# A change to a kernel

A Trainium2 kernel in raw Bass. Each change is traced through the code before it is run; then its result is given, and at the end why.

## The inputs

From the reference program:

~~~python
D_MODEL = 2048
BATCH = 1
SEQ = 256
DEPTH = 1
HEAD_DIM = 128
N_HEADS = D_MODEL // HEAD_DIM
N_HEADS_SB = N_HEADS // 2
N_HEADS_DIL = N_HEADS - N_HEADS_SB
D_SB = N_HEADS_SB * HEAD_DIM
D_DIL = N_HEADS_DIL * HEAD_DIM
QKV_WIDTH = 3 * (D_SB + D_DIL)
DILATED_BRANCHES = ((128, 1), (512, 4), (2048, 16))
QUERY_BLOCK = 128
D_FF = 5504
CONV_WIDTH = 3
ROPE_THETA = 10000.0
RMS_EPS = 1e-6
MIX_WIDTH = D_MODEL
LRU_WIDTH = MIX_WIDTH // 2
GMLP_WIDTH = MIX_WIDTH - LRU_WIDTH
IN_WIDTH = 2 * LRU_WIDTH + 2 * GMLP_WIDTH
LRU_HEADS = 8
LRU_HEAD_DIM = LRU_WIDTH // LRU_HEADS
CONV_WIDTH_2 = 4
CONV_LEFT = 2
LRU_C = 8.0
GMLP_HEADS = 8
GMLP_HEAD_DIM = GMLP_WIDTH // GMLP_HEADS
CHUNK = 128
PEER_HEADS = 8
PEER_KEYS = 128
PEER_EXPERTS = PEER_KEYS * PEER_KEYS
PEER_TOPK = 16
PEER_QDIM = 256
PEER_HALF = PEER_QDIM // 2
PEER_BLOCK = 128
EPS = 1e-6
_drawn_inputs = setup_inputs
def setup_inputs(seed=0):
    out = dict(first_inputs(seed))
    for name, value in second_inputs(seed + 1).items():
        if name != "x":
            out[name + "_2"] = value
    return out
def setup_inputs(seed=0):
    import zlib
    import numpy as np
    out = dict(_drawn_inputs(seed))
    spreads = {}
    factors = {'mix_norm_g_2': 3.428,
     'lru_b_a_2': 32.302,
     'lru_b_x_2': 8.0,
     'gmlp_ln_g_2': 35.243,
     'gmlp_ln_b_2': 38.586,
     'ffn_norm_g_2': 30.168,
     'final_norm_g_2': 8.019,
     'conv_b_2': 2.908,
     'gmlp_b_s_2': 3.747}
    for name, (base, spread) in spreads.items():
        noise = np.random.default_rng([zlib.crc32(name.encode()), seed]).standard_normal(out[name].shape)
        drawn = base * np.exp(spread * noise) if base else spread * noise
        out[name] = __import__('jax').numpy.asarray(drawn.astype(out[name].dtype))
    for name, factor in factors.items():
        out[name] = (out[name] * factor).astype(out[name].dtype)
    return out
~~~

## The kernel

This version passes the check below. Parts that the changes do not touch are left out, as marked.

~~~python
import concourse.bass as bass
from concourse import mybir
import numpy as np
F32 = mybir.dt.float32
F32R = mybir.dt.float32r
U32 = mybir.dt.uint32
F16 = mybir.dt.float16
ALU = mybir.AluOpType
ACT = mybir.ActivationFunctionType
# ... lines 10 to 15 stand in the diff
EPS = 1e-6
SCALE = 128 ** -0.5
NEG = -1e30
KB = 1024
BASE = 16512
NR, NQ, LA = 3, 8, 4
RANGES = [(0, 43), (43, 86), (86, 128)]
NI = 43
# ... lines 24 to 35 left out
P_Q = P_WO2 + 4 * 16
P_U, P_VV = [], []
# ... lines 38 to 44 left out
def on_pool(u):
    g = 2 * u
    if P_IN <= g < P_WO2:
# ... lines 48 to 61 stand in the diff
    return slice(fb * 512, (fb + 1) * 512)
class Mat:
    def __init__(self, at, name, kb, n=KC):
        self.h = at(name + "h", kb, [128, n, T], F32R)
        self.l = at(name + "l", kb + n, [128, n, T], F32R)
def build(nc, A, out):
    sems = {}
    def S(name):
        if name not in sems:
            sems[name] = nc.alloc_semaphore("s_" + name)
        return sems[name]
    def at(name, kb, shape, dt=F32):
        return nc.alloc_sbuf_tensor_at(name, shape, dt, offset=BASE + int(kb * KB))
    RA, RB, RC = 78, 110, 142
    x = at("x", 0, [128, 2, D])
    raw = [at(f"raw{i}", 16 + 8 * i, [128, 4, 512]) for i in range(NR)]
    hiR = at("hiR", 40, [128, NQ, 512], F32R)
    loR = at("loR", 56, [128, NQ, 512], F32R)
    ident = at("ident", 72, [128, 128])
# ... lines 81 to 85 left out
    st = at("st", 75.5, [128, 256])
    eps, one = cst[:, 0:1], cst[:, 1:2]
    XA, XB = Mat(at, "XA", RA), Mat(at, "XB", RB)
    bank = [nc.alloc_psum_tensor(f"ps{i}", [128, 512], F32) for i in range(8)]
# ... lines 90 to 122 left out
    guT = at("guT", RA + KC + 8, [128, 8, T])
    xp = [at(f"xp{i}", RC + 36 + 1.0625 * i, [128, 260]) for i in range(8)]
    lR = [at(f"lR{i}", RC + 44.5 + 9 * i, [128, 2, T]) for i in range(2)]
    lI = [at(f"lI{i}", RC + 46.5 + 9 * i, [128, 2, T]) for i in range(2)]
    lT = [at(f"lT{i}", RC + 48.5 + 9 * i, [128, 2, T]) for i in range(2)]
# ... lines 128 to 146 stand in the diff
    sc = [at(f"sc{i}", o + 16 + i, [128, 2, 128]) for i in range(2)]
    sc2 = [at(f"sc2{i}", o + 18 + i, [128, 2, 128]) for i in range(2)]
    cand = [at(f"cand{i}", o + 20 + i, [128, 16, 16]) for i in range(2)]
    v16 = [at(f"v16{i}", o + 22 + i / 8, [128, 2, 16]) for i in range(2)]
    bs_ = at("bs_", o + 22.25, [128, 2, 8, 16])
    ixu = at("ixu", o + 23.25, [128, 2, 2, 8, 16], U32)
    pos = at("pos", o + 25.25, [128, 2, 8, 16], U32)
# ... lines 154 to 159 stand in the diff
    for name, n in (("w_in_v", 16), ("w_in_qk", 32), ("w_out", 16), ("w_up", 86), ("w_down", 43), ("w_gv", 8),
                    ("w_in2", 24), ("w_out2", 16), ("w_q", 16)):
        tiles += [A[name][i] for i in range(n)]
    for a, b in RANGES:
        tiles += [A["u"][i] for i in range(a, b)] + [A["v"][i] for i in range(a, b)]
# ... lines 165 to 174 left out
    def split_hi(e, g):
# ... lines 176 to 180 left out
        if g >= NQ:
            e.wait_ge(S("piece"), g - NQ + 2)
        e.copy(hiR[:, r:r + 2, :], raw[n % NR][:, q:q + 2, :]).then_inc(S("hi"), 1)
    def split_lo(e, g, pool=False):
# ... lines 185 to 187 left out
        e.wait_ge(S("hi"), g // 2 + 1)
        e.tensor_tensor(loR[:, r:r + 2, :], raw[n % NR][:, q:q + 2, :], hiR[:, r:r + 2, :].bitcast(F32),
                        ALU.subtract).then_inc(S("lo_pool" if pool else "lo_dve"), 1)
    def wait_piece(e, g):
        if on_pool(g // 2):
# ... lines 193 to 207 stand in the diff
        hi, lo = hiR[:, g % NQ, :], loR[:, g % NQ, :]
        for tb in range(2):
            ah_, al_ = xh[:, half(tb)], xl[:, half(tb)]
            e.matmul(dsts[tb], ah_, hi, start=first, stop=False)
            e.matmul(dsts[tb], ah_, lo, start=False, stop=False)
            m = e.matmul(dsts[tb], al_, hi, start=False, stop=last)
        m.then_inc(S("piece"), 1)
# ... lines 215 to 221 left out
    def dve_norm_scale(e, i, q):
        if q == 0:
            e.wait_ge(S(norm_load[i][0]), norm_load[i][1])
        for tb in range(2):
            e.scalar_tensor_tensor(norm_tmp[i][:, tb, quarter(q)], x[:, tb, quarter(q)], norm_rs[i][:, tb:tb + 1],
                                   norm_gain[i][:, quarter(q)], ALU.mult, ALU.mult).then_inc(S("ntmp"), 1)
    def pe_norm_turn(e, i, q):
        for tb in range(2):
            e.wait_ge(S("ntmp"), 8 * i + 2 * q + tb + 1)
# ... lines 231 to 238 left out
        for tb in range(2):
# ... lines 240 to 242 left out
    def dve_norm_lo(e, i, q):
        for tb in range(2):
            e.wait_ge(S("nhi"), 8 * i + 2 * q + tb + 1)
            e.tensor_tensor(norm_to[i].l[:, 4 * q:4 * q + 4, half(tb)],
                            bank[norm_bank(q, tb)][:, :].rearrange("p (k t) -> p k t", k=4),
                            norm_to[i].h[:, 4 * q:4 * q + 4, half(tb)].bitcast(F32),
                            ALU.subtract).then_inc(S("nlo"), 1)
# ... lines 250 to 255 left out
    def act_root(e, n, ss):
        e.activation(ss[:, 2:4], ss[:, 0:2], ACT.Sqrt, bias=eps, scale=1.0 / D).then_inc(S("sqrt"), 1)
# ... lines 258 to 261 left out
    def dve_sum_parts(e, n, col):
        e.reduce_sum(st[:, col + 8:col + 10], st[:, col:col + 8].rearrange("p (a b) -> p a b", a=2),
                     AX.X).then_inc(S("part"), 1)
# ... lines 265 to 270 left out
    def dve_out_evac(e, i, fb, end):
        cs = quarter(fb)
        if fb == 0:
            e.wait_ge(S(out_load[i][0]), out_load[i][1])
        e.wait_ge(S("piece"), end)
# ... lines 276 to 280 left out
    def act_out_square(e, i, fb, end):
        for tb in (1, 0):
# ... lines 283 to 287 left out
            e.activation(out_junk[i][:, tb, :], bank[out_banks[i][fb][tb]][:, :], ACT.Square,
                         accum_out=st[:, c:c + 1]).then_inc(S("fsq"), 1)
    def dve_branch(e, i):
# ... lines 291 to 295 left out
        for tb in range(2):
            for fb in range(4):
                cs = quarter(fb)
                e.scalar_tensor_tensor(x[:, tb, cs], out_fo[i][:, tb, cs], st[:, col + 12 + tb:col + 13 + tb],
                                       x[:, tb, cs], ALU.mult, ALU.add).then_inc(S("xb"), 1)
# ... lines 301 to 303 left out
    def act_branch(e, i):
# ... lines 305 to 307 left out
        for tb in range(2):
            for fb in range(4):
                e.wait_ge(S("xb"), 8 * i + 4 * tb + fb + 1)
                c = col + 16 + 4 * tb + fb
                e.activation(out_fo[i][:, tb, quarter(fb)], x[:, tb, quarter(fb)], ACT.Square,
                             accum_out=st[:, c:c + 1]).then_inc(S("xsq"), 1)
# ... lines 314 to 621 left out
    def act_mixer(e, s):
# ... lines 623 to 643 left out
        for p in range(4):
# ... lines 645 to 665 left out
            elif d == 25:
                for i in range(2):
# ... lines 668 to 670 left out
                    for v in range(2):
                        e.activation(lQ[i][:, v, :], lR[i][:, v, :], ACT.Exp,
                                     scale=st[:, 200 + 8 * v + c:201 + 8 * v + c]).then_inc(S("aexp"), 1)
# ... lines 674 to 678 left out
            elif d == 28:
                for i in range(2):
                    c = 2 * p + i
                    e.wait_ge(S("inev"), 6 * p + 2 + 2 * i)
                    e.activation(grT[:, c, :], grT[:, c, :], ACT.Gelu_apprx_tanh).then_inc(S("grg"), 1)
            elif d in (31, 32):
                c = 2 * p + d - 31
                e.wait_ge(S("hprod"), c + 1)
                e.copy(XA.h[:, c, :], lQ[c % 2][:, 0, :]).then_inc(S("l_hi"), 1)
        p, d = divmod(s - 25, 24)
        if d in (0, 4) and 0 <= p < 4:
            c = 2 * p + d // 4
            e.wait_ge(S("gm_mul"), c + 1)
            e.copy(XA.h[:, 8 + c, :], gm[c % 2][:, :]).then_inc(S("gm_hi"), 1)
    def dve_mixer(e, s):
        for p in range(4):
            d = s - 24 * p
            if d in (17, 18, 19):
                j = d - 16
                for i in range(2):
# ... lines 699 to 703 left out
                    e.scalar_tensor_tensor(lX[i][:, :], xp[c][:, j:j + T], lv[:, 8 * j + c:8 * j + c + 1],
                                           lX[i][:, :], ALU.mult, ALU.add).then_inc(S("xc"), 1)
# ... lines 706 to 715 left out
            elif d in (28, 29):
                i = d - 28
                e.wait_ge(S("lu"), 2 * p + i + 1)
                e.tensor_tensor_scan(lR[i][:, 0, :], lQ[i][:, 0, :], lI[i][:, 0, :], 0.0, ALU.mult,
                                     ALU.add).then_inc(S("scan"), 1)
                e.tensor_tensor_scan(lR[i][:, 1, ::-1], lQ[i][:, 1, ::-1], lI[i][:, 1, ::-1], 0.0, ALU.mult,
                                     ALU.add).then_inc(S("scan"), 1)
        p, d = divmod(s - 22, 24)
        if d in (0, 4) and 0 <= p < 4:
# ... lines 725 to 730 left out
            e.tensor_tensor(gm[c % 2][:, :].rearrange("p (a t) -> p a t", a=2),
                            bank[3][:, 0:T].rearrange("p (a t) -> p a t", a=2),
                            bsb[:, c:c + 1, :].to_broadcast([128, 2, 128]), ALU.add).then_inc(S("gm_add"), 1)
    def pool_mixer(e, s):
        for p in range(4):
# ... lines 736 to 741 left out
            elif d in (29, 30):
                i, c = d - 29, 2 * p + d - 29
                e.wait_ge(S("scan"), 2 * c + 2)
                e.tensor_tensor(lQ[i][:, 0, :], lR[i][:, 0, :], lR[i][:, 1, :], ALU.add).then_inc(S("hsum"), 1)
# ... lines 746 to 748 left out
            elif d in (31, 32):
                c = 2 * p + d - 31
                e.wait_ge(S("l_hi"), c + 1)
                e.tensor_tensor(XA.l[:, c, :], lQ[c % 2][:, 0, :], XA.h[:, c, :].bitcast(F32),
                                ALU.subtract).then_inc(S("l_lo"), 1)
# ... lines 754 to 760 left out
        if d in (0, 4) and 0 <= p < 4:
            c = 2 * p + d // 4
            e.wait_ge(S("gm_hi"), c + 1)
            e.tensor_tensor(XA.l[:, 8 + c, :], gm[c % 2][:, :], XA.h[:, 8 + c, :].bitcast(F32),
                            ALU.subtract).then_inc(S("gm_lo"), 1)
# ... lines 766 to 768 left out
    def dve_layer_norm(e, s):
        for tb in range(2):
            d = s - 2 * tb
            g = gv[:, tb, :]
            if d == 0:
                e.wait_ge(S("gv"), 4)
                e.reduce_sum(ln(tb, 0), g, AX.X).then_inc(S("ln_sum"), 1)
            elif d == 1:
# ... lines 777 to 779 left out
                e.tensor_scalar(g, g, ln(tb, 1), None, ALU.add).then_inc(S("ln_c"), 1)
            elif d == 4:
                e.wait_ge(S("ln_sq"), 2 * tb + 2)
                e.tensor_tensor(ln(tb, 2), ln(tb, 4), ln(tb, 5), ALU.add).then_inc(S("ln_var"), 1)
# ... lines 784 to 791 left out
    def act_layer_norm(e, s):
        for tb in range(2):
            d = s - 2 * tb
            if d == 3:
                e.wait_ge(S("ln_c"), tb + 1)
                for i in range(2):
                    jk = (lR if i == 0 else lI)[tb][:, :, :].rearrange("p a t -> p (a t)")
                    e.activation(jk, gv[:, tb, quarter(i)], ACT.Square, accum_out=ln(tb, 4 + i)).then_inc(S("ln_sq"), 1)
# ... lines 800 to 802 left out
    def pool_layer_norm(e, s):
        for tb in range(2):
            if s - 2 * tb == 9:
                e.wait_ge(S("ln_g"), tb + 1)
                if tb == 0:
                    e.wait_ge(S("mix_const"), 64)
# ... lines 809 to 815 stand in the diff
            for tb in range(2):
                if tb == 0:
                    e.wait_ge(S("qT"), 2 * h + 2)
                    if h == 0:
                        e.wait_ge(S("peer_const"), 64)
                if h:
                    e.wait_ge(S("tk_cp"), 2 * h + tb - 1)
                for p in range(2):
# ... lines 824 to 833 stand in the diff
                for i, a in enumerate((fl[4], fl[5], fl[7])):
                    m = e.transpose(bank[4][:, i * 128:(i + 1) * 128], a[:, :], ident[:, :])
                m.then_inc(S("d_tr"), 1)
    def act_choice(e, s):
        c, d = divmod(s - 4, 4)
        if d == 0 and 0 <= c < 16:
            e.wait_ge(S("piece"), P_Q + 4 * c + 4)
            e.copy(qT[c][:, :], bank[c % 4][:, 0:T]).then_inc(S("qT"), 1)
        h, d = divmod(s - TK0, TKP)
        if d == 1 and 0 <= h < 8:
            for tb in range(2):
                e.wait_ge(S("tk_sc"), 2 * h + tb + 1)
# ... lines 846 to 858 stand in the diff
    def dve_choice(e, s):
        lo8, hi8 = slice(0, 8), slice(8, 16)
        chains = [(0, 0), (0, 1), (1, 0), (1, 1)]
        for h in range(8):
# ... lines 863 to 882 left out
            elif d == 7:
                for tb in range(2):
                    e.tensor_tensor(cand[tb][:, :, :], v16[tb][:, 0, :].unsqueeze(2).to_broadcast([128, 16, 16]),
                                    v16[tb][:, 1:2, :].to_broadcast([128, 16, 16]), ALU.add).then_inc(S("tk"), 1)
# ... lines 887 to 898 left out
            elif d == 9:
                for tb in range(2):
                    e.wait_ge(S("tk"), 32 * h + 26 + tb + 1)
                    e.max(bs_[:, tb, h, hi8], cand[tb][:, :, :].rearrange("p a b -> p (a b)")).then_inc(S("tk"), 1)
                for tb in range(2):
# ... lines 904 to 911 stand in the diff
            sm, rc = st[:, 104:112], st[:, 112:120]
            def v2(a):
# ... lines 914 to 966 stand in the diff
                e.wait_ge(S("peer_const"), 64)
            if k >= 2:
                e.wait_ge(S("g_mm"), k - 1)
            e.tensor_tensor(OJ[v][:, :, :], selb[:, 1, ts].unsqueeze(2).to_broadcast([128, 4, 128]),
                            ioh[:, None, :].to_broadcast([128, 4, 128]), ALU.is_equal).then_inc(S("g_oj"), 1)
            e.tensor_tensor(OI[v][:, :, 0:ni], selb[:, 0, ts].unsqueeze(2).to_broadcast([128, 4, ni]),
                            ioh[:, None, i0:i1].to_broadcast([128, 4, ni]), ALU.is_equal).then_inc(S("g_oi"), 1)
            e.wait_ge(S("g_oi"), k + 1)
            e.tensor_tensor(OG[v][:, :, :, 0:ni], OI[v][:, None, :, 0:ni].to_broadcast([128, 2, 4, ni]),
                            selb[:, 2:4, ts].unsqueeze(3).to_broadcast([128, 2, 4, ni]), ALU.mult).then_inc(
                S("g_og"), 1)
# ... lines 978 to 987 stand in the diff
                                 stop=(w == 1))
            m.then_inc(S("g_mm"), 1)
# ... lines 990 to 1017 stand in the diff
            pe_norm_turn(e, 0, q)
        for fb in range(4):
# ... lines 1020 to 1034 left out
        for n, (fb, k) in enumerate(WO_ORDER):
# ... lines 1036 to 1060 left out
        for fb in range(4):
# ... lines 1062 to 1070 left out
        for fb in range(2):
# ... lines 1072 to 1087 left out
        for fb in range(4):
# ... lines 1089 to 1103 left out
        for c in range(16):
            if c == 0:
                e.wait_ge(S("x2"), 8)
            elif c >= 4:
                e.wait_ge(S("qT"), c - 3)
            for q in range(4):
                if c == 0:
                    e.wait_ge(S("nlo"), 24 + 2 * q + 2)
# ... lines 1112 to 1143 stand in the diff
        e.activation(tmp0[:, 0, :], x[:, 0, :], ACT.Square, accum_out=ss[:, 0:1]).then_inc(S("x0sq"), 1)
        split_hi(e, 0)
        e.wait_ge(S("x0sq"), 1)
# ... lines 1147 to 1165 left out
        for n in range(64):
            split_hi(e, P_WO + n + LA)
            act_attention(e, 128 + n)
            for fb, end in ((0, 30), (1, 31), (2, 47)):
                if n == end + 1:
# ... lines 1171 to 1173 left out
                    e.wait_ge(S("piece"), P_WO + end + 1)
                    act_out_square(e, 0, fb, P_WO + end + 1)
        e.wait_ge(S("piece"), P_UP)
# ... lines 1177 to 1184 left out
        for n in range(4 * NF):
            split_hi(e, P_DN + n + LA)
            act_ffn(e, 8 * NF + n)
            if n % NF == 0 and n:
                e.wait_ge(S("piece"), P_DN + n)
                act_out_square(e, 1, n // NF - 1, P_DN + n)
        e.wait_ge(S("piece"), P_GV)
# ... lines 1192 to 1218 left out
        for r, (i0, i1) in enumerate(RANGES):
            n = 4 * (i1 - i0)
            for s in range(n):
# ... lines 1222 to 1244 stand in the diff
        pair = (2 * (fb % 2), 2 * (fb % 2) + 1)
        e.wait_ge(S("piece"), P_V + 16 * fb + 16)
        for tb in range(2):
            e.copy(vt[:, tb, quarter(fb)], bank[pair[tb]][:, :]).then_inc(S("vt"), 1)
    def act_gv(e, fb):
        e.wait_ge(S("piece"), P_GV + 16 * fb + 16)
        for tb in range(2):
            e.activation(gv[:, tb, quarter(fb)], bank[2 * fb + tb][:, :], ACT.Gelu_apprx_tanh).then_inc(S("gv"), 1)
    def act_x2_square(e, fb):
        for tb in range(2):
            e.wait_ge(S("x2"), 2 * fb + tb + 1)
            if fb:
                e.wait_ge(S("x2sq"), 2 * fb + tb - 1)
            e.activation(junk3[:, tb, :], x[:, tb, quarter(fb)], ACT.Square,
                         accum_out=st[:, 88 + 4 * tb + fb:89 + 4 * tb + fb]).then_inc(S("x2sq"), 1)
# ... lines 1260 to 1268 stand in the diff
        e.memset(cst[:, 1:2], 1.0).then_inc(S("cst"), 1)
        e.wait_ge(S("x1"), 16)
        e.scalar_tensor_tensor(tmp0[:, 1, :], x[:, 1, :], 1.0, x[:, 1, :], ALU.mult, ALU.mult,
                               accum_out=ss[:, 1:2]).then_inc(S("x1sq"), 1)
# ... lines 1273 to 1333 left out
        for r, (i0, i1) in enumerate(RANGES):
            n = 4 * (i1 - i0)
            for s in range(n):
# ... lines 1337 to 1355 stand in the diff
        e.wait_ge(S("gf"), 16)
        for tb in range(2):
            for fb in range(4):
                e.scalar_tensor_tensor(ot[:, tb, quarter(fb)], x[:, tb, quarter(fb)], st[:, 132 + tb:133 + tb],
                                       gf[:, quarter(fb)], ALU.mult, ALU.mult).then_inc(S("y_out"), 1)
    def dve_x2(e, fb):
        e.wait_ge(S("piece"), P_WO2 + 16 * fb + 16)
        for tb in range(2):
            e.tensor_tensor(x[:, tb, quarter(fb)], x[:, tb, quarter(fb)], bank[2 * (fb % 2) + tb][:, :],
                            ALU.add).then_inc(S("x2"), 1)
    def dve_lambda(e, i):
# ... lines 1367 to 1373 left out
        if n == 0:
            e.tensor_scalar(z2, e_, 2.0, None, ALU.add).then_inc(S("lam"), 1)
# ... lines 1376 to 1381 left out
        elif n == 4:
            e.tensor_scalar(pl, z2, 1.0 / 17, 1.0 / 15, ALU.mult, ALU.add).then_inc(S("lam"), 1)
        elif 5 <= n < 19:
            if n % 2:
                e.tensor_tensor(pl, pl, z2, ALU.mult).then_inc(S("lam"), 1)
            else:
                e.tensor_scalar(pl, pl, 1.0 / (13 - (n - 6)), None, ALU.add).then_inc(S("lam"), 1)
# ... lines 1389 to 1392 left out
        elif n == 21:
            e.scalar_tensor_tensor(sp_, pl, 2.0, sp_, ALU.mult, ALU.add).then_inc(S("lam"), 1)
# ... lines 1395 to 1398 left out
    def pool_program(e):
# ... lines 1400 to 1413 left out
        for s in range(64):
            split_lo(e, P_Q + s + LA, True)
        for r, (i0, i1) in enumerate(RANGES):
# ... lines 1417 to 1427 stand in the diff
        load(e, "x0", x[:, 0, :], A["x"][0])
        load(e, "x1", x[:, 1, :], A["x"][1])
        load(e, "gp", gp[:, :], A["g_pre_mix"].partition_broadcast(128))
        load(e, "ident", ident[:, :], A["ident"])
# ... lines 1432 to 1436 left out
        for n in range(NR, NT):
# ... lines 1438 to 1447 left out
            elif n == P_DN // 4 + 4:
                e.wait_ge(S("piece"), P_DN)
                load(e, "ffn_const", g3[:, :], A["g_post_ffn"].partition_broadcast(128))
                load(e, "ffn_const", g4[:, :], A["g_mix2"].partition_broadcast(128))
            elif n == P_GV // 4 + 4:
                e.wait_ge(S("piece"), P_GV)
# ... lines 1454 to 1459 left out
                load(e, "mix_const", bsb[:, :, :].rearrange("p a b -> p (a b)"), A["bs"].partition_broadcast(128))
            elif n == P_WO2 // 4 + 7:
                e.wait_ge(S("gm_lo"), 8)
                load(e, "peer_const", g5[:, :], A["g_ffn2"].partition_broadcast(128))
# ... lines 1464 to 1469 stand in the diff
            for p in range(3):
                if n == P_IN // 4 + 6 * p + 10:
                    for i in range(2):
                        e.wait_ge(S("gates"), 2 * p + i + 1)
                        load(e, f"lw{i}", lw[i][:, :, :], A["lw"][2 * p + 2 + i])
        for n in range(4):
            tb, cs = n // 2, slice(1024 * (n % 2), 1024 * (n % 2) + 1024)
            e.wait_ge(S("y_out"), 2 * n + 2)
            e.dma_start(out[tb][:, cs], ot[:, tb, cs]).then_inc(S("out"), 16)
# ... lines 1479 to 1520 left out
def kernel(**inputs):
    import concourse.bacc as _bacc
    from concourse.bass_utils import run_bass_kernel_spmd as _run
    I = {n: np.asarray(a) for n, a in inputs.items()}
# ... lines 1525 to 1551 left out
        blocks += [w_in2[:, 2048 + c * 128:2048 + (c + 1) * 128] for c in (2 * p, 2 * p + 1)]
    a["w_in2"] = _stat(np.concatenate(blocks, 1))
    a["w_out2"] = _mov(I["w_out_2"][0], [(fb, k) for fb in range(4) for k in WO2_ORDER])
# ... lines 1555 to 1561 stand in the diff
                       0).transpose(1, 2, 0, 3)
    c8 = lambda v: v.reshape(-1, 8, 128).transpose(2, 0, 1).reshape(128, -1)
    a["lv"] = np.concatenate([c8(I["conv_w_2"][0]), c8(I["conv_b_2"][0]), c8(I["lru_b_a_2"][0]),
                              c8(I["lru_b_x_2"][0]), c8(I["lru_lambda_2"][0]),
# ... lines 1566 to 1576 left out
~~~

## The check

Each version is built for the chip and then run in the instruction-level simulator with its race detector on. The run must end, and the outputs must be finite and agree with the reference within bounds. A version can fail by a data race, a semaphore race, a deadlock, NaN or inf, wrong values, a read of memory that it has not written, or a refusal by the build. The simulator fills memory that was never written with NaN and refuses most reads of bytes that still belong to an earlier tile. The race detector takes semaphore waits and drains, with what follows from them, as order. Queue order serves between TensorE's matmuls and transposes, except in the row-tile case below; on another engine it does not order a compute instruction's write after an earlier compute instruction's read, whatever the distance. It also counts as data races, when nothing orders them, two engines on one PSUM bank and 32-partition quadrant, reads included; two matmuls from different row tiles of one tiling mode into one bank and quadrant; and two Pool instructions in which different Q7 cores both read or both write the same 16 partitions, the cores being counted from each operand's start partition. A wait on an engine's compute instruction covers its earlier compute instructions. Most reads of SBUF or PSUM bytes last written under another tensor's name are refused, padding included.

## Change 1, to the kernel above

~~~diff
--- before.py
+++ after.py
@@ -10,6 +10,8 @@
 AX = mybir.AxisListType
 D = 2048
 T = 256
+TS = 64
+TD = T - TS
 KC = D // 128
 FF = 5504
 NF = FF // 128
@@ -48,14 +50,19 @@
         return u % 6 == 0
     if P_Q <= g < P_U[0]:
         return u % 3 == 0
-    for r in range(3):
+    for r, (a, b) in enumerate(RANGES):
         if P_U[r] <= g < P_VV[r]:
-            return u % (2 if r == 0 else 3) == 0
+            return u % 2 == 0
+        if P_VV[r] <= g < P_VV[r] + 4 * (b - a):
+            return u % 3 == 0
     return False
 LO_COUNT, _n = [], {True: 0, False: 0}
 for _u in range(NP // 2):
     _n[on_pool(_u)] += 1
     LO_COUNT.append((_n[False], _n[True]))
+ROWS = TS
+SLOT = {90 + int(6.9 * k): k for k in range(2 * ROWS + 1)}
+LAST_SLOT = max(SLOT)
 def half(tb):
     return slice(tb * 128, (tb + 1) * 128)
 def quarter(fb):
@@ -128,19 +135,26 @@
     lQ = [at(f"lQ{i}", RC + 50.5 + 9 * i, [128, 2, T]) for i in range(2)]
     lX = [at(f"lX{i}", RC + 52.5 + 9 * i, [128, T]) for i in range(2)]
     gm = [at(f"gm{i}", RC + 62.5 + i, [128, T]) for i in range(2)]
-    junk3 = at("junk3", RC, [128, 2, 512])
-    S_ = at("S_", RB, [128, NI, T])
-    G_ = at("G_", RB + NI, [128, NI, T])
+    junk3 = at("junk3", RB + 28, [128, 2, 512])
+    ring = [at(f"ring{i}", 8 * i, [128, D]) for i in range(2)]
+    SG = NI * TD / 256
+    S_, ah = at("S_", RB, [128, NI, TD]), at("ah", RB, [128, NI, TD], F32R)
+    G_, al = at("G_", RB + SG, [128, NI, TD]), at("al", RB + SG, [128, NI, TD], F32R)
     tmp3 = at("tmp4", RB, [128, 2, D])
-    o = RB + 2 * NI
+    o = RB + 2 * SG
+    OJ = [at(f"OJ{i}", o + i, [128, 4, 128], F16) for i in range(2)]
+    OI = [at(f"OI{i}", o + 2 + 0.375 * i, [128, 4, NI], F16) for i in range(2)]
+    OG = [at(f"OG{i}", o + 2.75 + 0.6875 * i, [128, 2, 4, NI], F16) for i in range(2)]
+    o = RB + 2 * SG + 6.25
     selb = at("selb", o, [128, 4, T], F16)
     ioh = at("ioh", o + 2, [128, 128], F16)
-    OJ = [at(f"OJ{i}", o + 2.25 + i, [128, 4, 128], F16) for i in range(2)]
-    OI = [at(f"OI{i}", o + 4.25 + 0.375 * i, [128, 4, NI], F16) for i in range(2)]
-    OG = [at(f"OG{i}", o + 5 + 0.6875 * i, [128, 2, 4, NI], F16) for i in range(2)]
-    ah = at("ah", o + 6.375, [128, 2, T], F32R)
-    al = at("al", o + 8.375, [128, 2, T], F32R)
-    o = RB + NI
+    hrep, vsum = at("hrep", o + 2.25, [128, D]), at("vsum", o + 2.25, [128, D])
+    yT = at("yT", o + 10.25, [128, KC, TD])
+    idx = at("idx", o + 22.25, [128, ROWS], U32)
+    gs = at("gs", o + 22.5, [128, ROWS])
+    dots = at("dots", o + 22.75, [128, ROWS])
+    gated = at("gated", o + 23, [128, ROWS])
+    o = RB + SG
     qT = [at(f"qT{i}", o - 16 + i, [128, T]) for i in range(16)]
     g5 = at("g5", o, [128, D])
     skT = at("skT", o + 8, [128, 16, 128])
@@ -154,6 +168,8 @@
     io16 = at("io16", o + 26.25, [128, 16])
     eq = at("eq", o + 26.375, [128, 128, 16])
     fl = [at(f"fl{i}", o + 34.375 + i / 2, [128, 128]) for i in range(8)]
+    S_BUSY = int((SG - 16) * 256 / TD)
+    xd = nc.dram_tensor("x_mid", [2, 128, D], F32)
     gf = at("gf", RA + 16, [128, D])
     ot = at("ot", RA, [128, 2, D])
     tiles = []
@@ -193,15 +209,15 @@
             e.wait_ge(S("lo_pool"), LO_COUNT[g // 2][1])
         else:
             e.wait_ge(S("lo_dve"), LO_COUNT[g // 2][0])
-    def stationary(e, g, q, X, dst):
+    def stationary(e, g, q, X, dst, nt=T):
         wait_piece(e, g)
         hi, lo = hiR[:, g % NQ, :], loR[:, g % NQ, :]
         for j in range(4):
             k = 4 * q + j
             wh, wl = hi[:, j * 128:(j + 1) * 128], lo[:, j * 128:(j + 1) * 128]
-            e.matmul(dst, wh, X.h[:, k, :], start=(k == 0), stop=False)
-            e.matmul(dst, wh, X.l[:, k, :], start=False, stop=False)
-            m = e.matmul(dst, wl, X.h[:, k, :], start=False, stop=(k == KC - 1))
+            e.matmul(dst, wh, X.h[:, k, 0:nt], start=(k == 0), stop=False)
+            e.matmul(dst, wh, X.l[:, k, 0:nt], start=False, stop=False)
+            m = e.matmul(dst, wl, X.h[:, k, 0:nt], start=False, stop=(k == KC - 1))
         m.then_inc(S("piece"), 1)
     def moving(e, g, xh, xl, dsts, first, last):
         wait_piece(e, g)
@@ -809,7 +825,7 @@
                 e.tensor_tensor(gv[:, tb, :], gv[:, tb, :], lnb[:, :], ALU.add).then_inc(S("ln_out"), 1)
     TK0, TKP = 10, 8
     DEC0 = TK0 + 8 * TKP + 2
-    DECP = 14
+    DECP = 18
     def pe_choice(e, s):
         h, d = divmod(s - TK0, TKP)
         if d == 0 and 0 <= h < 8:
@@ -824,10 +840,10 @@
                     m = e.matmul(bank[4 + tb][:, half(p)], qT[2 * h + p][:, half(tb)], skT[:, 2 * h + p, :],
                                  start=True, stop=True)
                 m.then_inc(S("tk_sc"), 1)
-        for tb in range(2):
-            if s - (DEC0 + DECP * tb) == 13:
-                e.wait_ge(S("dec"), 16 * tb + 16)
-                if tb == 0:
+        for n in range(2):
+            if s - (DEC0 + DECP * n) == 13:
+                e.wait_ge(S("dec"), 16 * n + 16)
+                if n == 0:
                     e.wait_ge(S("tk_cp"), 15)
                 else:
                     e.wait_ge(S("sel"), 1)
@@ -846,13 +862,13 @@
                 if h:
                     e.wait_ge(S("tk"), 32 * (h - 1) + 20)
                 e.copy(sc[tb][:, :, :].rearrange("p a b -> p (a b)"), bank[4 + tb][:, 0:T]).then_inc(S("tk_cp"), 1)
-        for tb in range(2):
-            d = s - (DEC0 + DECP * tb)
+        for n, tb in enumerate((1, 0)):
+            d = s - (DEC0 + DECP * n)
             if d == 8:
-                e.wait_ge(S("dec"), 16 * tb + 13)
+                e.wait_ge(S("dec"), 16 * n + 13)
                 e.activation(fl[6][:, :], fl[6][:, :], ACT.Exp).then_inc(S("d_exp"), 1)
             elif d == 14:
-                e.wait_ge(S("d_tr"), tb + 1)
+                e.wait_ge(S("d_tr"), n + 1)
                 for i in range(2):
                     e.copy(selb[:, i, half(tb)], bank[4][:, i * 128:(i + 1) * 128]).then_inc(S("sel_ij"), 1)
                 e.mul(selb[:, 2, half(tb)], bank[4][:, 256:384], 4096.0).then_inc(S("sel_g"), 1)
@@ -904,8 +920,8 @@
                     e.wait_ge(S("tk"), 32 * h + 28 + tb + 1)
                     e.max_index(pos[:, tb, h, hi8], bs_[:, tb, h, hi8],
                                 cand[tb][:, :, :].rearrange("p a b -> p (a b)")).then_inc(S("tk"), 1)
-        for tb in range(2):
-            d = s - (DEC0 + DECP * tb)
+        for n, tb in enumerate((1, 0)):
+            d = s - (DEC0 + DECP * n)
             pa, pb, xi, xj, I_, J_, e1, g_ = fl
             pu = pos[:, tb, :, :].rearrange("p h k -> p (h k)")
             bv = bs_[:, tb, :, :]
@@ -914,53 +930,65 @@
                 return a[:, :].rearrange("p (h k) -> p h k", h=8)
             if d == 0:
                 e.wait_ge(S("tk"), 32 * 8)
-                if tb:
+                if n:
                     e.wait_ge(S("sel"), 1)
+                    e.wait_ge(S("sp_ix"), 5)
                 e.tensor_copy(pb[:, :], pu).then_inc(S("dec"), 1)
-                e.wait_ge(S("dec"), 16 * tb + 1)
+                e.wait_ge(S("dec"), 16 * n + 1)
                 e.tensor_scalar(pu, pu, 4, None, ALU.logical_shift_right).then_inc(S("dec"), 1)
-                e.wait_ge(S("dec"), 16 * tb + 2)
+                e.wait_ge(S("dec"), 16 * n + 2)
                 e.tensor_copy(pa[:, :], pu).then_inc(S("dec"), 1)
-                e.wait_ge(S("dec"), 16 * tb + 3)
+                e.wait_ge(S("dec"), 16 * n + 3)
                 e.scalar_tensor_tensor(pb[:, :], pa[:, :], -16.0, pb[:, :], ALU.mult, ALU.add).then_inc(S("dec"), 1)
             elif d in (1, 4):
                 p, place, xf = (0, pa, xi) if d == 1 else (1, pb, xj)
                 e.tensor_copy(xf[:, :], ixu[:, tb, p, :, :].rearrange("p h k -> p (h k)")).then_inc(S("dec"), 1)
-                if tb == 0 and d == 1:
+                if n == 0 and d == 1:
                     e.wait_ge(S("peer_const"), 64)
-                e.wait_ge(S("dec"), 16 * tb + (4 if d == 1 else 8))
+                e.wait_ge(S("dec"), 16 * n + (4 if d == 1 else 8))
                 e.tensor_tensor(eq[:, :, :], place[:, :].unsqueeze(2).to_broadcast([128, 128, 16]),
                                 io16[:, None, :].to_broadcast([128, 128, 16]), ALU.is_equal).then_inc(S("dec"), 1)
             elif d in (2, 5):
                 xf = xi if d == 2 else xj
-                e.wait_ge(S("dec"), 16 * tb + (6 if d == 2 else 10))
+                e.wait_ge(S("dec"), 16 * n + (6 if d == 2 else 10))
                 ev = eq[:, :, :].rearrange("p (h k) a -> p h k a", h=8)
                 e.tensor_tensor(ev, ev, v2(xf)[:, :, None, :].to_broadcast([128, 8, 16, 16]), ALU.mult).then_inc(S("dec"), 1)
             elif d in (3, 6):
-                e.wait_ge(S("dec"), 16 * tb + (7 if d == 3 else 11))
+                e.wait_ge(S("dec"), 16 * n + (7 if d == 3 else 11))
                 e.reduce_sum((I_ if d == 3 else J_)[:, :], eq[:, :, :], AX.X).then_inc(S("dec"), 1)
             elif d == 7:
                 e.tensor_tensor(v2(e1), bv, bv[:, :, 0:1].to_broadcast([128, 8, 16]), ALU.subtract).then_inc(S("dec"), 1)
             elif d == 9:
-                e.wait_ge(S("d_exp"), tb + 1)
+                e.wait_ge(S("d_exp"), n + 1)
                 e.reduce_sum(sm, v2(e1), AX.X).then_inc(S("dec"), 1)
-                e.wait_ge(S("dec"), 16 * tb + 14)
+                e.wait_ge(S("dec"), 16 * n + 14)
                 e.reciprocal(rc, sm).then_inc(S("dec"), 1)
-                e.wait_ge(S("dec"), 16 * tb + 15)
+                e.wait_ge(S("dec"), 16 * n + 15)
                 e.tensor_tensor(v2(g_), v2(e1), rc.unsqueeze(2).to_broadcast([128, 8, 16]), ALU.mult).then_inc(S("dec"), 1)
+            elif d == 10 and n == 0:
+                hi_, ids = slice(TD - 128, 128), xi
+                e.wait_ge(S("dec"), 16)
+                e.scalar_tensor_tensor(ids[hi_, :], I_[hi_, :], 128.0, J_[hi_, :], ALU.mult, ALU.add).then_inc(
+                    S("sp_ix"), 1)
+                e.wait_ge(S("sp_ix"), 1)
+                for j in range(2):
+                    ps, cs = slice(TS * j, TS * j + TS), slice(ROWS * j, ROWS * j + ROWS)
+                    e.tensor_copy(idx[ps, :], ids[hi_, cs]).then_inc(S("sp_ix"), 1)
+                    e.tensor_copy(gs[ps, :], g_[hi_, cs]).then_inc(S("sp_ix"), 1)
             elif d == 14:
-                e.wait_ge(S("sel_g"), tb + 1)
+                e.wait_ge(S("sel_g"), n + 1)
                 e.scalar_tensor_tensor(selb[:, 3, half(tb)], bank[4][:, 256:384], 4096.0, selb[:, 2, half(tb)],
                                        ALU.mult, ALU.subtract).then_inc(S("sel"), 1)
     GATE0 = [DEC0 + 2 * DECP + 2 - 4 * 16, 1, 1]
-    GATE_STEP = [2.0, 2.55, 2.5]
+    GATE_STEP = [2.3, 3.3, 3.2]
+    NG = TD // 4
     def gate_at(r, s):
-        return [n for n in range(T // 4) if GATE0[r] + int(GATE_STEP[r] * n) == s]
+        return [n for n in range(NG) if GATE0[r] + int(GATE_STEP[r] * n) == s]
     def dve_gates(e, r, s):
         i0, i1 = RANGES[r]
         ni = i1 - i0
         for n in gate_at(r, s):
-            k, v = 64 * r + n, n % 2
+            k, v = NG * r + n, n % 2
             ts = slice(4 * n, 4 * n + 4)
             if k == 0:
                 e.wait_ge(S("sel"), 2)
@@ -978,10 +1006,10 @@
     def pe_gates(e, r, s):
         ni = RANGES[r][1] - RANGES[r][0]
         for n in gate_at(r, s - 2):
-            k, v, b = 64 * r + n, n % 2, 4 + n % 4
+            k, v, b = NG * r + n, n % 2, u_bank(r) + 2 + n % 2
             e.wait_ge(S("g_og"), k + 1)
-            if n >= 4:
-                e.wait_ge(S("g_ev"), k - 3)
+            if n >= 2:
+                e.wait_ge(S("g_ev"), k - 1)
             for j in range(4):
                 for w in range(2):
                     m = e.matmul(bank[b][:, ni * j:ni * j + ni], OJ[v][:, j, :], OG[v][:, w, j, 0:ni], start=(w == 0),
@@ -990,28 +1018,147 @@
     def act_gates(e, r, s):
         ni = RANGES[r][1] - RANGES[r][0]
         for n in gate_at(r, s - 3):
-            k, b = 64 * r + n, 4 + n % 4
+            k, b = NG * r + n, u_bank(r) + 2 + n % 2
             e.wait_ge(S("g_mm"), k + 1)
-            if n == 0 and r:
-                e.wait_ge(S("gated_s"), RANGES[r][0])
             e.mul(G_[:, 0:ni, 4 * n:4 * n + 4], bank[b][:, 0:4 * ni].rearrange("p (t i) -> p i t", t=4),
                   1.0 / 4096).then_inc(S("g_ev"), 1)
-    def pool_act(e, r, i):
-        e.wait_ge(S("s_gelu"), i + 1)
-        e.wait_ge(S("g_ev"), 64 * r + 64)
-        s_ = S_[:, i - RANGES[r][0], :]
-        e.tensor_tensor(s_, s_, G_[:, i - RANGES[r][0], :], ALU.mult).then_inc(S("gated_s"), 1)
-    def act_act(e, r, i):
-        e.wait_ge(S("gated_s"), i + 1)
-        if i >= 2:
-            n = i - 2
-            q = next(q for q in range(3) if RANGES[q][0] <= n < RANGES[q][1])
-            e.wait_ge(S("piece"), P_VV[q] + 4 * (n - RANGES[q][0]) + 4)
-        e.copy(ah[:, i % 2, :], S_[:, i - RANGES[r][0], :]).then_inc(S("a_hi"), 1)
-    def dve_act(e, r, i):
-        e.wait_ge(S("a_hi"), i + 1)
-        e.tensor_tensor(al[:, i % 2, :], S_[:, i - RANGES[r][0], :], ah[:, i % 2, :].bitcast(F32),
-                        ALU.subtract).then_inc(S("a_lo"), 1)
+    def pool_act(e, r, p):
+        i, odd = divmod(p + 8, 2)
+        i0, i1 = RANGES[r]
+        if odd or not 0 <= i < i1 - i0:
+            return
+        e.wait_ge(S("s_gelu"), i0 + i + 1)
+        if i == 0:
+            e.wait_ge(S("g_ev"), NG * (r + 1))
+        e.tensor_tensor(G_[:, i, :], S_[:, i, :], G_[:, i, :], ALU.mult).then_inc(S("gated_s"), 1)
+    def act_act(e, r, p):
+        i, odd = divmod(p + 6, 2)
+        i0, i1 = RANGES[r]
+        if odd or not 0 <= i < i1 - i0:
+            return
+        e.wait_ge(S("gated_s"), i0 + i + 1)
+        e.copy(ah[:, i, :], G_[:, i, :]).then_inc(S("a_hi"), 1)
+    def dve_act(e, r, p):
+        i, odd = divmod(p + 5, 2)
+        i0, i1 = RANGES[r]
+        if odd or not 0 <= i < i1 - i0:
+            return
+        e.wait_ge(S("a_hi"), i0 + i + 1)
+        e.tensor_tensor(al[:, i, :], G_[:, i, :], ah[:, i, :].bitcast(F32), ALU.subtract).then_inc(S("a_lo"), 1)
+    def u_bank(r):
+        return 4 * (r % 2)
+    def v_bank(r, h, b):
+        return (u_bank(r) + 4 * (1 - h)) % 8 + b
+    def experts_out(e, r, h, i, w):
+        i0, i1 = RANGES[r]
+        g = P_VV[r] + 2 * (i1 - i0) * h + 2 * i + w
+        wait_piece(e, g)
+        hi, lo = hiR[:, g % NQ, :], loR[:, g % NQ, :]
+        for j in range(4):
+            c = 4 * w + j
+            wh, wl = hi[:, j * 128:(j + 1) * 128], lo[:, j * 128:(j + 1) * 128]
+            dst = bank[v_bank(r, h, c // 2)][:, TD * (c % 2):TD * (c % 2) + TD]
+            e.matmul(dst, wh, ah[:, i, :], start=(i == 0 and c % 2 == 0), stop=False, skip_group_check=True)
+            e.matmul(dst, wh, al[:, i, :], start=False, stop=False, skip_group_check=True)
+            m = e.matmul(dst, wl, ah[:, i, :], start=False, stop=(i == i1 - i0 - 1), skip_group_check=True)
+        m.then_inc(S("piece"), 1)
+    def v_sum(e, r, h, b, add):
+        n = 2 * (RANGES[r][1] - RANGES[r][0])
+        e.wait_ge(S("piece"), P_VV[r] + n * (h + 1) - (b < 2))
+        to = yT[:, 8 * h + 2 * b:8 * h + 2 * b + 2, :]
+        ps = bank[v_bank(r, h, b)][:, 0:2 * TD].rearrange("p (c t) -> p c t", c=2)
+        if add:
+            e.wait_ge(S("v_sum"), 8 * (r - 1) + 4 * h + b + 1)
+            e.tensor_tensor(to, to, ps, ALU.add).then_inc(S("v_sum"), 1)
+        else:
+            e.copy(to, ps).then_inc(S("v_sum"), 1)
+    def act_v_sum(e, r, s):
+        n = 2 * (RANGES[r][1] - RANGES[r][0])
+        for h in range(2):
+            for b in range(4):
+                if r == 0 and s == n * (h + 1) + 1 + b // 2:
+                    v_sum(e, r, h, b, False)
+    def dve_v_sum(e, r, s):
+        n = 2 * (RANGES[r][1] - RANGES[r][0])
+        for h in range(2):
+            for b in range(4):
+                if r and s == n * (h + 1) + 1 + b // 2:
+                    v_sum(e, r, h, b, True)
+    def pool_rows(e, s):
+        k = SLOT.get(s - 1, -1)
+        todo = []
+        if s == min(SLOT) - 16:
+            e.wait_ge(S("sp_ix"), 5)
+            e.wait_ge(S("x_out"), 16)
+            todo = [0, 1]
+        elif k >= 0 and k != ROWS:
+            m = k - (k > ROWS)
+            if m + 2 < 2 * ROWS:
+                e.wait_ge(S("sp_use"), m + 1)
+                todo = [m + 2]
+        for m in todo:
+            e.indirect_dma_start(ring[m % 2][:, :], None, A["u_rows" if m < ROWS else "v_rows"],
+                                 bass.IndirectOffsetOnAxis(ap=idx[:, m % ROWS:m % ROWS + 1], axis=0)).then_inc(
+                S(f"row{m % 2}"), 16)
+    def act_rows(e, s):
+        if SLOT.get(s - 1) == ROWS:
+            e.wait_ge(S("sp_use"), ROWS)
+            e.activation(gated[:, :], dots[:, :], ACT.Gelu_apprx_tanh).then_inc(S("sp_gelu"), 1)
+    def dve_rows(e, s):
+        k = SLOT.get(s)
+        if k is not None and k < ROWS:
+            e.wait_ge(S(f"row{k % 2}"), 16 * (k // 2 + 1))
+            if k == 0:
+                e.wait_ge(S("hrep"), 32)
+            rg = ring[k % 2][:, :]
+            e.scalar_tensor_tensor(rg, rg, 1.0, hrep[:, :], ALU.mult, ALU.mult, accum_out=dots[:, k:k + 1]).then_inc(
+                S("sp_use"), 1)
+        elif k is not None and k > ROWS:
+            m, j = k - 1, k - 1 - ROWS
+            e.wait_ge(S(f"row{m % 2}"), 16 * (m // 2 + 1))
+            rg = ring[m % 2][:, :]
+            if j == 0:
+                e.wait_ge(S("sp_a"), 1)
+                e.tensor_scalar(vsum[:, :], rg, gated[:, 0:1], None, ALU.mult).then_inc(S("sp_use"), 1)
+            else:
+                e.wait_ge(S("sp_use"), m)
+                e.scalar_tensor_tensor(vsum[:, :], rg, gated[:, j:j + 1], vsum[:, :], ALU.mult, ALU.add).then_inc(
+                    S("sp_use"), 1)
+        if SLOT.get(s - 3) == ROWS:
+            e.wait_ge(S("sp_gelu"), 1)
+            e.wait_ge(S("sp_ix"), 5)
+            e.wait_ge(S("sp_use"), ROWS)
+            e.tensor_tensor(gated[:, :], gated[:, :], gs[:, :], ALU.mult).then_inc(S("sp_a"), 1)
+    Y_Q = [144, 148]
+    def pe_y_turn(e, fq):
+        e.wait_ge(S("v_sum"), 16 + 2 * fq + 2)
+        if fq >= 2:
+            e.wait_ge(S("xacc"), 2 * (fq - 2) + 2)
+        for tb, n in ((0, 128), (1, TD - 128)):
+            b = v_bank(2, 0, 2 * (fq % 2) + tb)
+            for j in range(4):
+                m = e.transpose(bank[b][0:n, j * 128:(j + 1) * 128], yT[:, 4 * fq + j, 128 * tb:128 * tb + n], ident[:, :])
+            m.then_inc(S("y_tr"), 1)
+    def dve_y_sum(e, fq):
+        cs = quarter(fq)
+        for tb, n in ((0, 128), (1, TD - 128)):
+            b = v_bank(2, 0, 2 * (fq % 2) + tb)
+            e.wait_ge(S("y_tr"), 2 * fq + tb + 1)
+            e.tensor_tensor(x[0:n, tb, cs], x[0:n, tb, cs], bank[b][0:n, :], ALU.add).then_inc(S("xacc"), 1)
+    def dve_rows_sum(e):
+        e.wait_ge(S("x_in"), 16)
+        e.wait_ge(S("sp_use"), 2 * ROWS)
+        hi_ = slice(TD - 128, 128)
+        e.tensor_tensor(x[hi_, 1, :], x[hi_, 1, :], vsum[TS:2 * TS, :], ALU.add).then_inc(S("sp_x"), 1)
+        e.wait_ge(S("sp_x"), 1)
+        e.tensor_tensor(x[hi_, 1, :], x[hi_, 1, :], vsum[0:TS, :], ALU.add).then_inc(S("sp_x"), 1)
+    def act_x_square(e, fq):
+        for tb in range(2):
+            e.wait_ge(S("xacc"), 2 * fq + tb + 1)
+            if tb:
+                e.wait_ge(S("sp_x"), 2)
+            e.activation(ot[:, tb, quarter(fq)], x[:, tb, quarter(fq)], ACT.Square,
+                         accum_out=st[:, 120 + 4 * tb + fq:121 + 4 * tb + fq]).then_inc(S("xfsq"), 1)
     def pe_program(e):
         e.wait_ge(S("ident"), 16)
         for q in range(4):
@@ -1112,32 +1259,32 @@
                 stationary(e, P_Q + 4 * c + q, q, XA, bank[c % 4][:, 0:T])
                 pe_choice(e, 4 * c + q)
         for r, (i0, i1) in enumerate(RANGES):
-            for i in range(i0, i1):
-                b = (i - i0) % 4
-                if i - i0 < 4:
+            n = i1 - i0
+            for i in range(n):
+                if r and i == 0:
+                    e.wait_ge(S("v_sum"), 8 * r - 4)
+                if r == 0 and i == 0:
+                    e.wait_ge(S("qT"), 16)
+                if i >= 2:
+                    e.wait_ge(S("s_gelu"), i0 + i - 1)
+                for q in range(4):
+                    stationary(e, P_U[r] + 4 * i + q, q, XA, bank[u_bank(r) + i % 2][:, 0:TD], TD)
                     if r == 0:
-                        e.wait_ge(S("qT"), 16)
-                    else:
-                        e.wait_ge(S("xacc"), 8 * r - 7 + 2 * b)
-                else:
-                    e.wait_ge(S("s_gelu"), i - 3)
-                for q in range(4):
-                    s = 4 * (i - i0) + q
-                    stationary(e, P_U[r] + s, q, XA, bank[b][:, 0:T])
-                    if r == 0:
-                        pe_choice(e, 64 + s)
-                    elif s == 0:
-                        e.wait_ge(S("xacc"), 8 * r)
-                    pe_gates(e, r, s)
-            for s in range(4 * (i1 - i0), 4 * (i1 - i0) + 4):
-                pe_gates(e, r, s)
+                        pe_choice(e, 64 + 4 * i + q)
+                    pe_gates(e, r, 4 * i + q)
+            e.wait_ge(S("v_sum"), 8 * r)
             e.wait_ge(S("s_gelu"), i1)
-            e.wait_ge(S("g_ev"), 64 * (r + 1))
-            for i in range(i0, i1):
-                e.wait_ge(S("a_lo"), i + 1)
-                for fb in range(4):
-                    moving(e, P_VV[r] + 4 * (i - i0) + fb, ah[:, i % 2, :], al[:, i % 2, :],
-                           [bank[fb][:, :], bank[4 + fb][:, :]], i == i0, i == i1 - 1)
+            e.wait_ge(S("g_ev"), NG * (r + 1))
+            for h in range(2):
+                for i in range(n):
+                    if h == 0:
+                        e.wait_ge(S("a_lo"), i0 + i + 1)
+                    for w in range(2):
+                        experts_out(e, r, h, i, w)
+                        if r == 2 and 2 * n * h + 2 * i + w in Y_Q:
+                            pe_y_turn(e, Y_Q.index(2 * n * h + 2 * i + w))
+        for fq in range(2, 4):
+            pe_y_turn(e, fq)
     def act_program(e):
         ss = st[:, 0:6]
         e.wait_ge(S("x0"), 16)
@@ -1222,23 +1369,24 @@
                 split_hi(e, P_U[r] + s + LA)
                 if r == 0:
                     act_choice(e, 64 + s)
+                if r:
+                    act_v_sum(e, r - 1, P_U[r] - P_VV[r - 1] + s)
                 if s % 4 == 0 and s:
                     act_gelu(e, r, i0 + s // 4 - 1)
                 act_gates(e, r, s)
+                act_act(e, r, s - n)
+                act_rows(e, P_U[r] - P_U[0] + s)
             act_gelu(e, r, i1 - 1)
-            for s in range(n, n + 4):
-                act_gates(e, r, s)
-            act_act(e, r, i0)
             for s in range(n):
                 split_hi(e, P_VV[r] + s + LA)
-                if s % 4 == 1 and i0 + s // 4 + 1 < i1:
-                    act_act(e, r, i0 + s // 4 + 1)
-        for fb in range(4):
-            for tb in range(2):
-                k = 16 + 2 * fb + tb + 1
-                e.wait_ge(S("xacc"), k)
-                e.activation(ot[:, tb, quarter(fb)], x[:, tb, quarter(fb)], ACT.Square,
-                             accum_out=st[:, 120 + 4 * tb + fb:121 + 4 * tb + fb]).then_inc(S("xfsq"), 1)
+                act_act(e, r, s)
+                act_v_sum(e, r, s)
+                act_rows(e, P_VV[r] - P_U[0] + s)
+                for fq in range(2):
+                    if r == 2 and s == Y_Q[fq] + 8:
+                        act_x_square(e, fq)
+        for fq in range(2, 4):
+            act_x_square(e, fq)
         e.wait_ge(S("part"), 6)
         act_root(e, 6, st[:, 128:134])
     def act_values(e, fb):
@@ -1260,9 +1408,11 @@
     def act_gelu(e, r, i):
         i0 = RANGES[r][0]
         e.wait_ge(S("piece"), P_U[r] + 4 * (i - i0) + 4)
-        if r == 0 and i == NI - 16:
-            e.wait_ge(S("tk_sc"), 16)
-        e.activation(S_[:, i - i0, :], bank[(i - i0) % 4][:, 0:T], ACT.Gelu_apprx_tanh).then_inc(S("s_gelu"), 1)
+        if i == 0:
+            e.wait_ge(S("hrep"), 32)
+        elif i == S_BUSY:
+            e.wait_ge(S("sel"), 2)
+        e.activation(S_[:, i - i0, :], bank[u_bank(r) + (i - i0) % 2][:, 0:TD], ACT.Gelu_apprx_tanh).then_inc(S("s_gelu"), 1)
     def dve_program(e):
         ss = st[:, 0:6]
         e.memset(cst[:, 0:1], EPS).then_inc(S("cst"), 1)
@@ -1337,19 +1487,25 @@
                 split_lo(e, P_U[r] + s + LA)
                 if r == 0:
                     dve_choice(e, 64 + s)
+                if r:
+                    dve_v_sum(e, r - 1, P_U[r] - P_VV[r - 1] + s)
                 dve_gates(e, r, s)
-            for s in range(n, n + 4):
-                dve_gates(e, r, s)
-            dve_act(e, r, i0)
+                dve_act(e, r, s - n)
+                dve_rows(e, P_U[r] - P_U[0] + s)
             for s in range(n):
                 split_lo(e, P_VV[r] + s + LA)
-                if s % 4 == 1 and i0 + s // 4 + 1 < i1:
-                    dve_act(e, r, i0 + s // 4 + 1)
-            for fb in range(4):
-                for tb in range(2):
-                    e.wait_ge(S("piece"), P_VV[r] + n - 3 + fb)
-                    e.tensor_tensor(x[:, tb, quarter(fb)], x[:, tb, quarter(fb)], bank[4 * tb + fb][:, :],
-                                    ALU.add).then_inc(S("xacc"), 1)
+                dve_act(e, r, s)
+                dve_v_sum(e, r, s)
+                dve_rows(e, P_VV[r] - P_U[0] + s)
+                if r == 2 and s == Y_Q[0]:
+                    dve_rows_sum(e)
+                for fq in range(2):
+                    if r == 2 and s == Y_Q[fq] + 5:
+                        dve_y_sum(e, fq)
+        for b in range(4):
+            v_sum(e, 2, 1, b, True)
+        for fq in range(2, 4):
+            dve_y_sum(e, fq)
         e.wait_ge(S("xfsq"), 8)
         dve_sum_parts(e, 6, 120)
         dve_root(e, 6, st[:, 128:134])
@@ -1417,11 +1573,12 @@
             n = 4 * (i1 - i0)
             for s in range(n):
                 split_lo(e, P_U[r] + s + LA, True)
-            pool_act(e, r, i0)
+                pool_act(e, r, s - n)
+                pool_rows(e, P_U[r] - P_U[0] + s)
             for s in range(n):
-                if s % 4 == 0 and i0 + s // 4 + 1 < i1:
-                    pool_act(e, r, i0 + s // 4 + 1)
                 split_lo(e, P_VV[r] + s + LA, True)
+                pool_act(e, r, s)
+                pool_rows(e, P_VV[r] - P_U[0] + s)
     def load(e, name, dst, src):
         e.dma_start(dst, src).then_inc(S(name), 16)
     def sp_program(e):
@@ -1464,6 +1621,14 @@
                 load(e, "peer_const", skT[:, :, :], A["skT"])
                 load(e, "peer_const", io16[:, :], A["iota"][0:16].partition_broadcast(128))
                 load(e, "peer_const", ioh[:, :], A["iota_h"].partition_broadcast(128))
+            elif n == P_Q // 4 + 4:
+                e.wait_ge(S("ntmp"), 32)
+                load(e, "x_out", xd.ap().rearrange("t p d -> p t d"), x[:, :, :])
+                for j in range(2):
+                    load(e, "hrep", hrep[TS * j:TS * j + TS, :], tmp3[TD - 128:128, 1, :])
+            elif n == (P_U[0] + LAST_SLOT + LA) // 4 + 2:
+                e.wait_ge(S("sp_use"), 2 * ROWS)
+                load(e, "x_in", x[:, :, :], xd.ap().rearrange("t p d -> p t d"))
             elif n == P_VV[2] // 4 + 4:
                 e.wait_ge(S("piece"), P_VV[2])
                 load(e, "gf", gf[:, :], A["g_final"].partition_broadcast(128))
@@ -1555,7 +1720,10 @@
     a["w_q"] = _stat(I["peer_w_q_2"][0])
     a["u"] = np.ascontiguousarray(I["peer_u_2"][0].reshape(128, 128, KC, 128).transpose(0, 3, 2, 1)).reshape(
         128, 128, 2048)
-    a["v"] = I["peer_v_2"][0].reshape(128, 128, 2048)
+    v = I["peer_v_2"][0].reshape(128, 128, 4, 512)
+    a["v"] = np.stack([v[i, :, 2 * h + w] for i0, i1 in RANGES for h in range(2) for i in range(i0, i1)
+                       for w in range(2)]).reshape(-1, 4, 128, 512).transpose(0, 2, 1, 3).reshape(128, 128, 2048)
+    a["u_rows"], a["v_rows"] = I["peer_u_2"][0], I["peer_v_2"][0]
     a["skT"] = I["peer_sub_keys_2"][0].reshape(16, 128, 128).transpose(2, 0, 1)
     a["wsT"] = I["gmlp_w_s_2"][0].transpose(2, 0, 1)
     a["lw"] = np.stack([I["lru_w_a_2"][0][0], I["lru_w_a_2"][0][1], I["lru_w_x_2"][0][0], I["lru_w_x_2"][0][1]],
~~~

### Trace

1. Hunks in order.
   - TS=64, TD=192; `on_pool`, ROWS=64 and SLOT change.
   - SBUF map: junk3, ring, S_/ah, G_/al, OJ/OI/OG, selb, ioh, hrep/vsum, yT, idx, gs, dots, gated and the choice buffers move or appear. S_BUSY and DRAM x_mid are new.
   - `stationary` gains nt.
   - The decode runs tb=1 first, adds semaphore sp_ix and fills idx and gs.
   - Gates shrink to NG=48 per range and use banks u_bank+2 and +3.
   - `pool_act`, `act_act` and `dve_act` are re-timed, G_ holding the product.
   - `experts_out` and `v_sum` put transposed results into PSUM and yT.
   - The row path is new: row0, row1, sp_use, sp_gelu, sp_a, sp_x.
   - The tail turns yT back into x (y_tr, xacc).
   - SP adds x_out, hrep and x_in; the host repacks v and adds u_rows and v_rows.

2. SBUF end. SG = 43*192/256 = 32.25, so the second `o` is RB+64.5+6.25 = RB+70.75. hrep starts at RB+73, yT at RB+81 (16*192*4 = 12288 bytes), idx at RB+93, and gated ends at RB+94 = 204 KB. In bytes that is 16512 + 208896 = 225408, below 229376. It fits.

3. Overlap of the choice buffers with the gates. eq spans RB+58.625 to 66.625, fl spans 66.625 to 70.625, and OJ/OI/OG span 64.5 to 68.625. Can a gate overwrite fl or eq early? At k == 0 DVE does `e.wait_ge(S("sel"), 2)`. The second sel follows sel_g, which follows d_tr, which follows dec 32. selb begins at 70.75, above fl. Closed by that wait.

4. S_ against qT and tmp4. qT starts at RB+16.25. S_ slot 20 ends at 15.75 and slot 21 ends at 16.5; S_BUSY = int(16.25*256/192) = 21, where ACT waits sel 2. DEC0 = 76, so the second decode's d=14 falls at s = 108, while `act_gelu(0, 21)` comes at s = 64+88 = 152. No cycle. For slot 0, `e.wait_ge(S("hrep"), 32)` protects tmp4 from being overwritten under the two DMAs.

5. g5 moves to RC+0.25 and junk3 to RB+28. What occupies RC+0.25 to RC+11 when peer_const loads after gm_lo 8 stands in lines left out. junk3 lies in XB.l, whose readers at that point are not printed. Nothing is concluded from either.

6. PSUM banks. r=0: U in 0 and 1, gates in 2 and 3, V half 0 in 4-7, V half 1 in 0-3. r=1: U in 4 and 5, gates in 6 and 7, waiting `v_sum` 4; V half 0 returns to 0-3 after `v_sum` 8. r=2: U in 0 and 1 after `v_sum` 12. Two outputs share a bank as columns 0:192 and 192:384. `start=(i == 0 and c % 2 == 0)` clears the bank's bits once, so the odd output's first matmul overwrites and later ones add. As the Trainium skill's PSUM page puts it, of groups open at once in a shared bank and quadrant only the first matmul issued there may carry the clearing flag. The accumulation is sound.

7. Evacuation. For n=86, h=0 waits piece P_VV+85 for b<2 and +86 otherwise. At w=0 the channels c=0..3 fill local banks 0 and 1, so +85 is exact. The half-1 sums fall at steps 173 and 174, which are s=1 and 2 of the next U range. DVE for r=1 waits `v_sum` 8*0+4h+b+1, ACT's matching write of yT. These counts agree.

8. In-place splits. Pool writes G_[i] from S_[i]; ACT waits gated_s before writing ah over S_[i]; DVE waits a_hi before al goes over G_[i]. PE waits a_lo. In the next range the first gelu waits a U piece, behind all V matmuls, and G_ is rewritten only after a later g_mm. Both rewrites are ordered.

9. Row ring. Slots 0 and 1 of ring cover x. Pool waits sp_ix 5 (one STT plus four copies) and x_out 16. x_out itself follows ntmp 32. For m=2, Pool waits sp_use 1; a middle m=66 waits 65; the last, 127, waits 126. Row semaphores reach 16*(m//2+1), one transfer in flight on each. After u row 63, gelu waits sp_use 64 and gated waits sp_gelu. vsum overwrites hrep after sp_a, which follows every dot. The row counts close.

10. Reload. LAST_SLOT = 90+int(883.2) = 973, so x_in follows the fetch of tile offset (973+4)//4+2 = 246. The next tile's first group is 988, split by ACT at step 984. sp_use reaches 128 at DVE step 973, whose own split call is for group 977 in tile 244 and returns, since the group is odd. No circular wait. `dve_rows_sum` runs at 856+144 = 1000.

11. Operands across partitions. The index copies `e.tensor_copy(idx[ps, :], ids[hi_, cs])` have one input, and the STT before them uses 64:128 for all operands. In `dve_rows` every input starts at 0. What of `dve_rows_sum`? hi_ is slice(64, 128). The first sum reads x[64:128] and vsum[64:128], so both inputs start at 64.

12. The second is `e.tensor_tensor(x[hi_, 1, :], x[hi_, 1, :], vsum[0:TS, :], ALU.add)`. x starts at partition 64 and vsum at 0. Both are SBUF tensors. Is a PSUM exemption available? `vsum` comes from `at(...)`, an SBUF allocation, and `x` does too. The VectorE page of the Trainium skill says the compiler back end compares the start partitions of the SBUF inputs of `tensor_tensor` and refuses the instruction with NCC_IBIR297 when they differ. Here 64 differs from 0, and no line copies the low half to the high partitions first. `e.wait_ge(S("sp_x"), 1)` orders the two sums but does not alter the operands.

13. Other shifted operands. `dve_y_sum` takes x[0:n] with a PSUM input at 0, and `act_x_square` has one tensor input. hrep is replicated by DMA. Step 12 is the only mismatch printed.

14. Weighing. Memory, bank use and row waits hold where printed; step 5 leaves a possible overlap unseen. The operand mismatch is static and met while building, ahead of any schedule-dependent fault. The forecast is a refusal by the build at the second add in `dve_rows_sum`.

Verdict before the run: the build refuses it (chance of passing: 8 in 100).

### Result

The version passed the check. It also gave the right result on a Trainium2 chip.

## Why change 1 passed

A near version failed with a data race:

~~~text
RaceCondition: Single-core race (core 0)
WRITE(junk3_139) without proper synchronization with prior op WRITE(g5_178) that updates s_peer_const to 16, but this WRITE only waited on s_peer_const >= 0. The prior op is SDMA packets on HWDGE queue of SP (qSPDynamicHW) engines 0,1,2,3,4,5,6,7,8,9,10,11,12,13,14,15 (#264 on engine 0).
Prior Instruction I-738 :  SP DMACopy wait:S[s_gm_lo]>=8 out=[dt.float32@g5_178_set:[[2048, 128], [1, 2048]]] in=[dt.float32@in_g_ffn2_dram_set:[[0, 128], [1, 2048]]] queue=qSPDynamicHW mode=Copy oob_is_err=True cce_op=AluOpType.bypass single_packet=False ant_dge_precooked=True  update:S[s_peer_const]+=16
[cut]
~~~

From that version to this one:

~~~diff
--- before.py
+++ after.py
@@ -136,5 +136,5 @@
     lX = [at(f"lX{i}", RC + 52.5 + 9 * i, [128, T]) for i in range(2)]
     gm = [at(f"gm{i}", RC + 62.5 + i, [128, T]) for i in range(2)]
-    junk3 = at("junk3", RC, [128, 2, 512])
+    junk3 = at("junk3", RB + 28, [128, 2, 512])
     ring = [at(f"ring{i}", 8 * i, [128, D]) for i in range(2)]
     SG = NI * TD / 256
~~~

The rule comes from the code and the message: a DMA of SP and a compute instruction that write the same bytes need a wait between them.

The risky place is `junk3`. `SG = NI * TD / 256` gives 32.25, so `o = RB + SG` puts `g5` at 142.25 KB, where it used to be at 153. A 4 KB `junk3` at `RC` would fill 142 to 146 KB. `load(e, "peer_const", g5[:, :], ...)` waits only for `gm_lo` 8, and `act_x2_square` waits on `x2`, never on `peer_const`. That is the near version's message: `WRITE(junk3_139)` against `WRITE(g5_178)`, with `s_peer_const >= 0`.

`junk3 = at("junk3", RB + 28, [128, 2, 512])` occupies 138 to 142 KB, ending 0.25 KB below `g5`. The new place shares bytes with `qT` 11 to 15. The same engine, ACT, writes them later, behind `e.wait_ge(S("piece"), P_Q + 4 * c + 4)`. PE reaches those pieces through `nlo`, likely behind the norm built on the squares; part of that chain is left out. The place is also in `XB.l`. `x2` follows `P_WO2` pieces, after the `w_in2` matmuls in TensorE order, which are likely its last readers.

The trace in hindsight. Step 12 decided wrongly. It rested on "refuses the instruction with NCC_IBIR297 when they differ". The operands do differ, 64 against 0, and that page does say so, yet the version was built, passed and was right on the chip. Page and result disagree, and no printed line explains why.

The same page's hang rule was not applied. The second add starts its inputs in quadrants 2 and 0. The next Vector instructions in `dve_program` start at partition 0, so the change of start quadrant from 2 makes the first of them held, and no hang is predicted.

Step 5 saw `g5` at `RC+0.25` and `junk3` at `RB + 28`, but stopped at "Nothing is concluded from either". Subtracting the printed offsets would have shown that the two are disjoint, and why `junk3` moved. The bytes it shares with `qT` were not visited. Step 14 carried this on as "a possible overlap unseen", and it repeated the error of step 12 in "static and met while building", on which its forecast of a refusal rests. Most of the other counts hold on recount.

To carry over. When a size change moves a base offset, recompute the byte range of every buffer placed from it and of fixed neighbours such as scratch outputs, then find a wait for each new overlap. For a Vector instruction with SBUF inputs in different quadrants, also test the hang rule against the Vector instructions that follow it, up to the first that is held or comes behind a wait on it or an explicit drain.
